# A change to a kernel

A Trainium2 kernel in raw Bass. Each change is traced through the code before it is run; then its result is given, and at the end why.

## The inputs

From the reference program:

~~~python
D_MODEL = 1024
BATCH = 1
SEQ = 512
DEPTH = 1
CHUNK = 64
QUERY_BLOCK = 2 * CHUNK
SB_HEADS = 8
SB_HEAD_DIM = 64
SB_WIDTH = SB_HEADS * SB_HEAD_DIM
CONV_GROUPS = 8
CONV_WIDTH = D_MODEL // 2
CONV_K = 3
N_BRANCHES = 2
IN_WIDTH = 3 * SB_WIDTH + 3 * CONV_WIDTH + N_BRANCHES * D_MODEL
PEER_HEADS = 8
PEER_QUERY_DIM = 256
PEER_HALF = PEER_QUERY_DIM // 2
N_KEYS = 128
N_EXPERTS = N_KEYS * N_KEYS
PEER_TOPK = 16
PEER_TOKEN_BLOCK = 128
RMS_EPS = 1e-6
kernel_name = 'hybrid_stickbreak_shortconv_peer'
_drawn_inputs = setup_inputs
def setup_inputs(seed: int = 0) -> dict:
    key = jax.random.key(seed)
    ks = jax.random.split(key, 16)
    f32 = jnp.float32
    nrm = lambda k, shape, s: jax.random.normal(k, shape, f32) * s
    return {
        'x': nrm(ks[0], (BATCH, SEQ, D_MODEL), 1.0),
        'norm_mix': 1.0 + nrm(ks[1], (DEPTH, D_MODEL), 0.02),
        'w_in': nrm(ks[2], (DEPTH, D_MODEL, IN_WIDTH), D_MODEL ** -0.5),
        'conv_w': nrm(ks[3], (DEPTH, CONV_K, 1, CONV_WIDTH), CONV_K ** -0.5),
        'conv_b': nrm(ks[4], (DEPTH, CONV_WIDTH), 0.01),
        'w_branch_a': nrm(ks[5], (DEPTH, SB_WIDTH, D_MODEL), SB_WIDTH ** -0.5),
        'w_branch_b': nrm(ks[6], (DEPTH, CONV_WIDTH, D_MODEL), CONV_WIDTH ** -0.5),
        'w_out': nrm(ks[7], (DEPTH, D_MODEL, D_MODEL), D_MODEL ** -0.5),
        'norm_ffn': 1.0 + nrm(ks[8], (DEPTH, D_MODEL), 0.02),
        'w_q': nrm(ks[9], (DEPTH, D_MODEL, PEER_HEADS * PEER_QUERY_DIM), D_MODEL ** -0.5),
        'sub_keys': nrm(ks[10], (DEPTH, PEER_HEADS, 2, N_KEYS, PEER_HALF), PEER_HALF ** -0.5),
        'expert_u': nrm(ks[11], (DEPTH, N_EXPERTS, D_MODEL), D_MODEL ** -0.5),
        'expert_v': nrm(ks[12], (DEPTH, N_EXPERTS, D_MODEL), PEER_HEADS ** -0.5),
        'final_norm': 1.0 + nrm(ks[13], (D_MODEL,), 0.02),
    }
def setup_inputs(seed=0):
    import zlib
    import numpy as np
    out = dict(_drawn_inputs(seed))
    spreads = {}
    factors = {'conv_b': 4.98, 'final_norm': 7.535, 'norm_ffn': 2.675}
    for name, (base, spread) in spreads.items():
        noise = np.random.default_rng([zlib.crc32(name.encode()), seed]).standard_normal(out[name].shape)
        drawn = base * np.exp(spread * noise) if base else spread * noise
        out[name] = __import__('jax').numpy.asarray(drawn.astype(out[name].dtype))
    for name, factor in factors.items():
        out[name] = (out[name] * factor).astype(out[name].dtype)
    return out
~~~

## The kernel

This version passes the check below. Parts that the changes do not touch are left out, as marked.

~~~python
from contextlib import ExitStack
import numpy as np
import concourse.bass as bass
from concourse import mybir
F = mybir.dt.float32
R = mybir.dt.float32r
U32 = mybir.dt.uint32
ALU = mybir.AluOpType
ACT = mybir.ActivationFunctionType
X = mybir.AxisListType.X
ds = bass.ds
P = 128
T = 512
D = 1024
NB = T // P
C = D // P
# ... lines 17 to 22 left out
KEYS = 128
# ... lines 24 to 29 left out
PRIMED = 1
# ... lines 31 to 36 left out
DB = NB - 1
DT = DB * P
SPARSE = NB - 1
SLOTS = HEADS * TOPK
STEPS = KEYS
# ... lines 42 to 45 left out
    def put(self, name, kb, shape, dt=F):
        return self.nc.alloc_sbuf_tensor_at(name, shape, dt, offset=self.base + int(kb * KB))
def mix_program(nc, sem, psum, m, a, acc, sT, const, u_raw, u_in, u_view, score, rank, gain, st):
    ident, iota, tri, ones, causal, gap, vecs = (const[k] for k in (
        "ident", "iota", "tri", "ones", "causal", "gap", "vecs"))
    xh, xl = sT
# ... lines 52 to 58 left out
    raw = [m.put(f"raw{i}", 116 + 4 * i, [P, C, P]) for i in range(3)]
# ... lines 60 to 90 left out
    S = {n: sem(n) for n in (
        "rows_in key_in sq_done var_ready root_ready xn_ready vec_T vec_in xT_full xT_hi xT_lo "
        "vT_full v_ready z_full z_copied abs_done soft_done sp_ready sp_hi sp_lo t_full "
        "t_used arg_ready att_ready av_full av_hi av_lo cv_y cv_hi cv_lo "
        "mg_sum mg_hi mg_lo oT_full x_added sum_consts xn_more scales "
        "key_T key_ready s_full s_out gain_in consts vchain vmax conv wcol made raw_b").split()}
# ... lines 97 to 109 left out
    with nc.Block() as block:
        @block.sync
        def _(sp_):
# ... lines 113 to 122 left out
            def load(slot, r, src):
                sp_.wait_ge(S["rows_in"], 64)
                sp_.wait_ge(w_lo[slot], r + PRIMED)
                n = src.shape[1]
                sp_.dma_start(raw[slot][:, 0:n, :], src).then_inc(raw_in[slot], 16)
# ... lines 128 to 180 left out
        def _(pe):
# ... lines 182 to 326 left out
            def score_list(slot, i):
                pe.wait_ge(taken[slot], i + (L4 + C // 2 + 1))
                pe.wait_ge(S["s_out"], i * 2 + PRIMED)
                at = slice(i * 2 + slot, i * 2 + slot + 1) if isinstance(i, int) else ds(i * 2 + slot, 1)
# ... lines 331 to 345 left out
        def _(act):
# ... lines 347 to 356 left out
            def norm_hi(first, gain):
                for c in range(C):
                    act.wait_ge(S["xT_full"], first + c + 1)
                    nc.scalar.activation(xh[:, c, :], nb_ring[c % 4][:], ACT.Copy,
                                         scale=vecs[:, gain + c:gain + c + 1]).then_inc(S["xT_hi"], 1)
# ... lines 362 to 366 left out
            def softplus(p, e):
                act.wait_ge(S["abs_done"], p * 2 + e + 1)
                nc.scalar.activation(sp[:, e, :], sp[:, e, :], ACT.Exp, scale=-1.0).then_inc(S["soft_done"], 1)
                act.wait_ge(S["soft_done"], p * 4 + 2 * e + 1)
                nc.scalar.activation(sp[:, e, :], sp[:, e, :], ACT.Ln, bias=1.0).then_inc(S["soft_done"], 1)
            def softplus_hi(p, e):
                act.wait_ge(S["sp_ready"], p * 2 + e + 1)
                nc.scalar.activation(sph[:, e, :], sp[:, e, :], ACT.Copy).then_inc(S["sp_hi"], 1)
# ... lines 375 to 377 left out
            def attention_hi(p):
                act.wait_ge(S["av_full"], p + 1)
                nc.scalar.activation(ath[:, ds(p, 1), :] if not isinstance(p, int) else ath[:, p:p + 1, :],
                                     av[:], ACT.Copy).then_inc(S["av_hi"], 1)
            def take(slot, r, out, func=ACT.Copy, scale=1.0):
                act.wait_ge(tile_done[slot], r + 1)
                nc.scalar.activation(out, pj[slot][:], func, scale=scale).then_inc(taken[slot], 1)
            def high(slot, r):
                act.wait_ge(raw_in[slot], r * 16 + 16)
                act.wait_ge(tile_done[slot], r)
                nc.scalar.activation(wh[slot][:], raw[slot][:], ACT.Copy).then_inc(w_hi[slot], 1)
# ... lines 389 to 401 left out
            def conv_hi(t):
                at = slice(t, t + 1) if isinstance(t, int) else ds(t, 1)
                act.wait_ge(S["cv_y"], t + 1)
                nc.scalar.activation(cvh[:, at, :], cy[:].unsqueeze(1), ACT.Copy).then_inc(S["cv_hi"], 1)
# ... lines 406 to 433 left out
            def gated(r, c, before=None):
# ... lines 435 to 449 left out
                at = slice(c, c + 1) if isinstance(c, int) else ds(c, 1)
                act.wait_ge(S["mg_sum"], c + 1)
                nc.scalar.activation(mgh[:, at, :], ga[:].unsqueeze(1), ACT.Copy).then_inc(S["mg_hi"], 1)
# ... lines 453 to 456 left out
            def take_keys(g):
                act.wait_ge(S["key_T"], g + 1)
                nc.scalar.activation(keyT[:, 4 * g:4 * g + 4, :], zt[1 + g % 2][:], ACT.Copy).then_inc(S["key_ready"], 1)
# ... lines 460 to 491 left out
        def _(dve):
# ... lines 493 to 497 left out
            def normed(first):
# ... lines 499 to 503 left out
                nc.vector.tensor_scalar(var, ss[:, 0, :], 1.0 / D, EPS, ALU.mult, ALU.add).then_inc(S["var_ready"], 1)
                dve.wait_ge(S["root_ready"], first + 1)
# ... lines 506 to 509 left out
                nc.vector.tensor_tensor(rs, rs, tmp, ALU.mult).then_inc(S["scales"], 1)
                dve.wait_ge(S["scales"], first + 1)
                for b in range(NB // 2):
                    nc.vector.tensor_scalar(xn[:, b, :], acc[:, b, :], rs[:, b:b + 1], None,
                                            ALU.mult).then_inc(S["xn_ready"], 1)
            def norm_lo(first, gain):
                for c in range(C):
                    dve.wait_ge(S["xT_hi"], first + c + 1)
                    nc.vector.scalar_tensor_tensor(xl[:, c, :], nb_ring[c % 4][:], vecs[:, gain + c:gain + c + 1],
                                                   xh[:, c, :].bitcast(F), ALU.mult,
                                                   ALU.subtract).then_inc(S["xT_lo"], 1)
# ... lines 521 to 538 left out
            def soft(p, e):
                dve.wait_ge(S["soft_done"], p * 4 + 2 * e + 2)
                nc.vector.scalar_tensor_tensor(sp[:, e, :], z[:, e, :], 0.0, sp[:, e, :], ALU.max,
                                               ALU.add).then_inc(S["vmax"], 1)
# ... lines 543 to 546 left out
            def soft_lo(p, e):
                dve.wait_ge(S["sp_hi"], p * 2 + e + 1)
                nc.vector.tensor_tensor(spl[:, e, :], sp[:, e, :], sph[:, e, :].bitcast(F), ALU.subtract).then_inc(S["sp_lo"], 1)
# ... lines 550 to 560 left out
            def attention_lo(p):
                dve.wait_ge(S["av_hi"], p + 1)
                at = slice(p, p + 1) if isinstance(p, int) else ds(p, 1)
                nc.vector.tensor_tensor(atl[:, at, :], av[:].unsqueeze(1), ath[:, at, :].bitcast(F),
                                        ALU.subtract).then_inc(S["av_lo"], 1)
            wcol = m.put("wcol", 198.5, [P, 4])
            def convolve(t):
                def step(n, ins):
                    ins.then_inc(S["conv"], 1)
                    dve.wait_ge(S["conv"], t * 3 + n)
                cols = vecs[:, 16:32].rearrange("p (k t) -> p k t", k=4)
                at = slice(t, t + 1) if isinstance(t, int) else ds(t, 1)
                nc.vector.tensor_copy(wcol[:].unsqueeze(2), cols[:, :, at]).then_inc(S["wcol"], 1)
# ... lines 574 to 576 left out
                nc.vector.tensor_tensor(cz[:, 2:2 + T], pj[2][:], cc[:], ALU.mult).then_inc(taken[2], 1)
# ... lines 578 to 581 left out
                nc.vector.tensor_tensor(cy[:], cy[:], cb[:], ALU.mult).then_inc(S["cv_y"], 1)
                dve.wait_ge(S["cv_hi"], t + 1)
                nc.vector.tensor_tensor(cvl[:, at, :], cy[:].unsqueeze(1), cvh[:, at, :].bitcast(F),
                                        ALU.subtract).then_inc(S["cv_lo"], 1)
# ... lines 586 to 602 left out
            with dve.Fori(0, C) as c:
# ... lines 604 to 606 left out
                nc.vector.tensor_tensor(ga[:], ga[:], pj[2][:], ALU.mult).then_inc(taken[2], 1)
                dve.wait_ge(taken[2], c + (PAIRS + CT + 1))
                nc.vector.tensor_tensor(ga[:], ga[:], gb[:], ALU.add).then_inc(S["mg_sum"], 1)
                dve.wait_ge(S["mg_hi"], c + 1)
                nc.vector.tensor_tensor(mgl[:, ds(c, 1), :], ga[:].unsqueeze(1), mgh[:, ds(c, 1), :].bitcast(F),
                                        ALU.subtract).then_inc(S["mg_lo"], 1)
            with dve.Fori(0, C) as c:
                dve.wait_ge(S["oT_full"], c + 1 + PRIMED)
                part = acc[:, :, ds(c * P, P)]
                nc.vector.tensor_tensor(part, part, tp[:].rearrange("p (b f) -> p b f", b=NB),
                                        ALU.add).then_inc(S["x_added"], 1)
# ... lines 618 to 631 left out
def rank_stage(nc, sem, m, score):
    left = m.put("left", 168, [P, 2, 2, KEYS])
# ... lines 634 to 639 left out
    ranked = sem("ranked")
    EACH = 33
    best8, rest8 = slice(0, 8), slice(8, 16)
    flat_c, flat_l = (t[:].rearrange("p u x y -> p u (x y)") for t in (cand, cleft))
    def rank(dve, g, k):
# ... lines 645 to 651 left out
        v, n0 = nc.vector, EACH * g
        parts = [(i, q, score[:, b, 2 * h + q, :], picks[:, s, h, 2 + q, :]) for i, (b, h, s) in enumerate(of) for q in range(2)]
        bests = [best[:, s, h, :] for b, h, s in of]
        if k == 0:
            for i, q, row, _ in parts:
                v.max(top[:, i, q, best8], row).then_inc(ranked, 1)
        elif k == 1:
            dve.wait_ge(ranked, n0 + 4)
            for i, q, row, place in parts:
                v.max_index(place[:, best8], top[:, i, q, best8], row).then_inc(ranked, 1)
        elif k == 2:
            for i, q, row, _ in parts:
                v.match_replace(left[:, i, q, :], top[:, i, q, best8], row, NEG).then_inc(ranked, 1)
        elif k == 3:
            dve.wait_ge(ranked, n0 + 12)
            for i, q, _, _ in parts:
                v.max(top[:, i, q, rest8], left[:, i, q, :]).then_inc(ranked, 1)
        elif k == 4:
            dve.wait_ge(ranked, n0 + 16)
            for i, q, _, place in parts:
                v.max_index(place[:, rest8], top[:, i, q, rest8], left[:, i, q, :]).then_inc(ranked, 1)
        elif k == 5:
            v.tensor_tensor(cand[:], top[:, :, 0, :].unsqueeze(3).broadcast_to([P, 2, TOPK, TOPK]),
                            top[:, :, 1, :].unsqueeze(2).broadcast_to([P, 2, TOPK, TOPK]), ALU.add).then_inc(ranked, 1)
        elif k == 6:
            dve.wait_ge(ranked, n0 + 21)
            for i in range(2):
                v.max(bests[i][:, best8], flat_c[:, i, :]).then_inc(ranked, 1)
        elif k == 7:
            dve.wait_ge(ranked, n0 + 23)
# ... lines 682 to 686 left out
        elif k == 9:
            dve.wait_ge(ranked, n0 + 25)
            for i in range(2):
                v.max(bests[i][:, rest8], flat_l[:, i, :]).then_inc(ranked, 1)
        elif k == 10:
            dve.wait_ge(ranked, n0 + 29)
            for i in range(2):
                v.max_index(pos[:, i, rest8], bests[i][:, rest8], flat_l[:, i, :]).then_inc(ranked, 1)
        elif k == 11:
            dve.wait_ge(ranked, n0 + 31)
            v.tensor_single_scalar(both_picks[:, :, 0, :], pos[:], 4, ALU.logical_shift_right).then_inc(ranked, 1)
            v.tensor_single_scalar(both_picks[:, :, 1, :], pos[:], TOPK - 1, ALU.bitwise_and).then_inc(ranked, 1)
# ... lines 699 to 714 stand in the diff
    return SLOTS + (n - 127) * SLOTS // (2 * ROUNDS)
def ring_plan():
# ... lines 717 to 719 left out
        before = users.setdefault(k, [])
# ... lines 721 to 724 left out
def experts_program(nc, sem, psum, m, a, acc, sT, const, score, rank_of, gain, st, hd, gd, raw, u_in, u_view, out):
    rank, ranked, EACH, best, picks = rank_of
    ident, iota = const["ident"], const["iota"]
    xh, xl = sT
    uh = [m.put(f"uh{i}", 84 + 4 * i, [P, C, P], R) for i in range(2)]
# ... lines 730 to 736 stand in the diff
    pick_f = m.put("pick_f", 56, [P, 2, HEADS, 2, TOPK])
    eq = [m.put(f"eq{i}", 76 + 4 * i, [P, HEADS * TOPK // 2, TOPK]) for i in range(2)]
    selT = m.put("selT", 180, [P, 2, DT])
    gate_hi = m.put("gate_hi", 183, [P, DT], R)
    gate_lo = m.put("gate_lo", 184.5, [P, DT])
# ... lines 742 to 747 left out
    ring = [m.put(f"ring{i}", kb, [P, D]) for i, kb in enumerate((187.75, 191.75, 195.75, 199.75, 203.75, 104, 180))]
    v_raw = [m.put(f"v_raw{i}", 52 + 16 * i, [P, G4, D]) for i in range(2)]
    vh = [m.put(f"vh{i}", kb, [P, G4, D], R) for i, kb in enumerate((112, 84))]
    vl = [m.put(f"vl{i}", kb, [P, G4, D], R) for i, kb in enumerate((128, 16))]
    dh = [m.put(f"dh{i}", kb, [P, G4, DT]) for i, kb in enumerate((144, 168))]
    dg = [m.put(f"dg{i}", kb, [P, DT // 32, G4, 32]) for i, kb in enumerate((150, 174))]
    wh = [m.put(f"dwh{i}", kb, [P, G4, DT], R) for i, kb in enumerate((156, 32))]
    wl = [m.put(f"dwl{i}", kb, [P, G4, DT], R) for i, kb in enumerate((162, 38))]
# ... lines 756 to 768 stand in the diff
    row_in = [sem(f"row_in{i}") for i in range(RING_D)]
    v_in, dg_in, dh_in, v_hi, v_lo, w_f, w_hi, w_lo, mm_done = (
# ... lines 771 to 777 stand in the diff
    HALF = STEPS // 2
    ORDER = {SPARSE: 0, 0: 1, 1: 2, 2: 3}
    with nc.Block() as block:
        @block.sync
        def _(sp_):
            for free in (*ut_full, *u_mm, *h_done, *g_full, S["g_evac"], S["g_sum"], *v_lo, *w_lo):
# ... lines 784 to 792 stand in the diff
            def load_acts(s, at):
                sp_.dma_start(dh[s][:].rearrange("p j t -> p (j t)").unsqueeze(1), hg[:, at, :]).then_inc(dh_in[s], 16)
# ... lines 795 to 815 stand in the diff
            for s in range(2):
                sp_.wait_ge(h_out[s], (HALF + PRIMED) * 16)
            with sp_.Fori(1, ROUNDS) as r:
                for s in range(2):
                    sp_.wait_ge(w_lo[s], r + PRIMED)
                    load_acts(s, ds(r * 2 + s, 1))
                    load_gates(s, ds(r * 2 + s, 1))
                    sp_.wait_ge(v_lo[s], r + PRIMED)
                    load_rows(s, ds(r * 2 + s, 1))
            for n, b in enumerate((SPARSE, *range(DB))):
                sp_.wait_ge(Z["normed"], n + 1)
                sp_.dma_start(out[0, b * P:(b + 1) * P, :], acc[:, b, :]).then_inc(Z["out"], 16)
# ... lines 828 to 893 stand in the diff
                                                    v[s][:, j, half * T:(half + 1) * T],
                                                    start=(first and j == 0 and n == 0),
                                                    stop=(final and j == G4 - 1 and n == 2))
                    if final:
# ... lines 898 to 906 stand in the diff
                for s in range(2):
                    down(s, r)
# ... lines 909 to 911 left out
        def _(act):
            def high(n):
# ... lines 914 to 920 stand in the diff
                act.wait_ge(h_out[s], r * 16 + PRIMED * 16)
                nc.scalar.activation(hb[s][:], zb[s][:, 0:DT], ACT.Gelu).then_inc(h_done[s], 1)
                act.wait_ge(h_done[s], r + 1 + PRIMED)
                act.dma_start(hv[:, r:r + 1, s, :], hb[s][:].unsqueeze(1)).then_inc(h_out[s], 16)
            def floats(b):
                act.wait_ge(ranked, EACH * {SPARSE: 8, 1: 12, 2: 16}[b])
                at = slice(0, 2) if b == SPARSE else slice(b - 1, b)
                nc.scalar.activation(pick_f[:, at], picks[:, at, :, 2:4, :], ACT.Copy).then_inc(S["picks_f"], 1)
            def exps(*blocks):
# ... lines 930 to 932 left out
                    act.wait_ge(S["exp_in"], ORDER[b] + 1)
                    nc.scalar.activation(gates, gates, ACT.Exp).then_inc(S["exp_out"], 1)
# ... lines 935 to 953 stand in the diff
                act.wait_ge(v_in[s], r * 16 + 16)
                nc.scalar.activation(vh[s][:], v_raw[s][:], ACT.Copy).then_inc(v_hi[s], 1)
            def weights_hi(s, r):
                act.wait_ge(w_f[s], r + 1)
                nc.scalar.activation(wh[s][:], dh[s][:], ACT.Copy).then_inc(w_hi[s], 1)
            high(0)
# ... lines 960 to 965 stand in the diff
                for b in (1, 2):
                    if n == FIRST + EVERY * b - 9:
                        floats(b)
                if n == 6:
                    exps(SPARSE, 0)
# ... lines 971 to 982 stand in the diff
                if n == STEPS - 2:
                    weights_hi(0, 0)
# ... lines 985 to 993 left out
            def norm(n, b):
                nc.scalar.activation(psum[:, 6 * T:8 * T], acc[:, b, :], ACT.Square, accum_out=ss[:, b:b + 1]).then_inc(Z["sq"], 1)
# ... lines 996 to 1000 left out
            for b in range(DB):
# ... lines 1002 to 1004 left out
        def _(pool):
            tables = a["expert_u"][0], a["expert_v"][0]
            def fetch(x):
# ... lines 1008 to 1010 left out
                if k == 5:
                    pool.wait_ge(ut_full[1], HALF + PRIMED)
# ... lines 1013 to 1016 left out
            def keys(b, p):
                half, q = slice(p // 2 * 4, p // 2 * 4 + 4), p % 2
                pool.wait_ge(S["picks_f"], {SPARSE: 1, 0: 1, 1: 2, 2: 3}[b])
                pool.wait_ge(S["eq_hot"], ORDER[b] * 4 + p + 1)
# ... lines 1021 to 1039 stand in the diff
                        keys(b, 2 * (n - n0))
                        keys(b, 2 * (n - n0) + 1)
                if n == 6:
                    pool.wait_ge(S["index_ready"], 1)
                    for x in range(RING):
                        fetch(x)
# ... lines 1046 to 1055 stand in the diff
        def _(dve):
# ... lines 1057 to 1063 stand in the diff
                of = picks[:, 0 if b == SPARSE or b == 1 else 1, half, q, :].unsqueeze(3)
                if p == 0:
                    dve.wait_ge(ranked, EACH * {SPARSE: 8, 0: 8, 1: 12, 2: 16}[b])
                if ORDER[b] * 4 + p >= 2:
                    dve.wait_ge(S["found"], ORDER[b] * 4 + p - 1)
                nc.vector.tensor_tensor(
                    eq[p % 2][:].rearrange("p (h k) x -> p h k x", h=HEADS // 2), of.broadcast_to([P, HEADS // 2, TOPK, TOPK]),
                    iota[:, 0:TOPK].unsqueeze(1).unsqueeze(1).broadcast_to([P, HEADS // 2, TOPK, TOPK]),
                    ALU.is_equal).then_inc(S["eq_hot"], 1)
            def found(b, p):
                half, q = slice(p // 2 * 64, p // 2 * 64 + 64), p % 2
                dve.wait_ge(S["eq_key"], ORDER[b] * 4 + p + 1)
                nc.vector.tensor_reduce(sel[:, ORDER[b] % 2, q, half], eq[p % 2][:], X, ALU.add).then_inc(S["found"], 1)
            def address():
                dve.wait_ge(S["found"], 4)
                nc.vector.scalar_tensor_tensor(index[:], sel[:, 0, 0, :], float(KEYS), sel[:, 0, 1, :], ALU.mult,
                                               ALU.add).then_inc(S["index_ready"], 1)
            def gate_in(b):
                gates = sel[:, ORDER[b] % 2, 2, :].rearrange("p (h k) -> p h k", h=HEADS)
                of = best[:, 0 if b == SPARSE or b == 1 else 1]
                nc.vector.tensor_tensor(gates, of, of[:, :, 0:1].broadcast_to([P, HEADS, TOPK]), ALU.subtract).then_inc(S["exp_in"], 1)
            def gate_out(b):
# ... lines 1086 to 1088 left out
                nc.vector.tensor_reduce(total[:, 0, :], gates, X, ALU.add).then_inc(S["gate_norm"], 1)
# ... lines 1090 to 1093 left out
                scaled = nc.vector.tensor_tensor(to, gates, total[:, 1, :].unsqueeze(2).broadcast_to([P, HEADS, TOPK]), ALU.mult)
                if b != SPARSE:
                    dve.wait_ge(S["found"], 4 * n + 4)
                    scaled.then_inc(S["sel_ready"], 1)
                else:
                    scaled.then_inc(S["weighed"], 1)
# ... lines 1100 to 1121 stand in the diff
                k = x % SLOTS
                dve.wait_ge(row_in[slot], uses * 16)
                if x < SLOTS:
                    nc.vector.scalar_tensor_tensor(at, at, 1.0, x3, ALU.mult, ALU.mult,
                                                   accum_out=dots[:, k:k + 1]).then_inc(S["row_used"], 1)
                else:
                    if x > SLOTS:
                        dve.wait_ge(S["row_used"], x)
                    nc.vector.scalar_tensor_tensor(acc3, at, weight[:, k:k + 1], acc3, ALU.mult, ALU.add).then_inc(S["row_used"], 1)
            def rows_lo(s, r):
                dve.wait_ge(v_hi[s], r + 1)
                nc.vector.tensor_tensor(vl[s][:], v_raw[s][:], vh[s][:].bitcast(F), ALU.subtract).then_inc(v_lo[s], 1)
            def weights_lo(s, r):
                dve.wait_ge(w_hi[s], r + 1)
                nc.vector.tensor_tensor(wl[s][:], dh[s][:], wh[s][:].bitcast(F), ALU.subtract).then_inc(w_lo[s], 1)
            def weights(s, r):
# ... lines 1138 to 1140 left out
                nc.vector.tensor_tensor(w, w, dg[s][:].rearrange("p b j n -> p j b n"), ALU.mult).then_inc(w_f[s], 1)
            for n in range(STEPS):
# ... lines 1143 to 1146 left out
                elif n == 3:
                    nc.vector.scalar_tensor_tensor(x3, acc3, st[:, 3, SPARSE:SPARSE + 1], gain[:].rearrange("p (c f) -> p c f", c=C),
                                                   ALU.mult, ALU.mult).then_inc(S["x3_ready"], 1)
# ... lines 1150 to 1174 left out
                for b in (1, 2):
                    t = n - (FIRST + EVERY * b - 34)
# ... lines 1177 to 1189 left out
                        found(b, 3)
                    elif t == 32:
                        gate_out(b)
# ... lines 1193 to 1199 stand in the diff
                    weights(0, 0)
                if n == STEPS - 2:
                    rows_lo(0, 0)
            weights_lo(0, 0)
            for z in range(1, 2 * ROUNDS):
                weights(z % 2, z // 2)
                rows_lo(z % 2, z // 2)
                weights_lo(z % 2, z // 2)
                if z == 1:
                    dve.wait_ge(S["dot_act"], 1)
                    dve.wait_ge(S["weighed"], 1)
                    nc.vector.tensor_tensor(weight[:], dots[:], gate3[:], ALU.mult).then_inc(S["weighed"], 1)
# ... lines 1212 to 1221 left out
            def norm_out(n, b):
                va, r, t = (x[:, b:b + 1] for x in (var, rs, tmp))
                dve.wait_ge(Z["sq"], n + 1)
                nc.vector.tensor_scalar(va, ss[:, b:b + 1], 1.0 / D, EPS, ALU.mult, ALU.add).then_inc(Z["var"], 1)
                dve.wait_ge(Z["root"], n + 1)
                chain(nc.vector.reciprocal(r, r))
                chain(nc.vector.tensor_tensor(t, r, r, ALU.mult))
                chain(nc.vector.tensor_tensor(t, t, va, ALU.mult))
                chain(nc.vector.tensor_scalar(t, t, -0.5, 1.5, ALU.mult, ALU.add))
                chain(nc.vector.tensor_tensor(r, r, t, ALU.mult))
                nc.vector.scalar_tensor_tensor(acc[:, b, :], acc[:, b, :], r, fnorm[:], ALU.mult,
                                               ALU.mult).then_inc(Z["normed"], 1)
            dve.wait_ge(Z["fn_in"], 16)
            norm_out(0, SPARSE)
            for k in range(2 * DB):
                if k % 2 == 0 and k:
                    norm_out(k // 2, k // 2 - 1)
                b, half = k // 2, k % 2
                dve.wait_ge(Z["sum_full"], k + 1)
                part = acc[:, b, half * T:(half + 1) * T]
                nc.vector.tensor_tensor(part, part, sums[k], ALU.add).then_inc(Z["added"], 1)
            norm_out(DB, DB - 1)
def layer(nc, a, out):
    ctx = ExitStack()
    with ctx:
        def sem(name):
            return ctx.enter_context(nc.semaphore(name))
        psum = ctx.enter_context(nc.psum_tensor("psum", [P, 8 * T], F))
        banks = [psum[:, i * T:(i + 1) * T] for i in range(8)]
        m = Map(nc, (nc.sbuf_base + 63) // 64 * 64)
        acc = m.put("acc", 0, [P, NB, D])
        sT = m.put("xTh", 16, [P, C, T], R), m.put("xTl", 32, [P, C, T], R)
        const = {n: m.put(n, 48 + i / 2, [P, P])
                 for i, n in enumerate(("ident", "iota", "tri", "ones", "causal", "gap"))}
        const["vecs"] = m.put("vecs", 51, [P, 32])
        score = m.put("score", 52, [P, NB, LISTS, KEYS])
        st = m.put("st", 198, [P, 5, NB])
# ... lines 1259 to 1266 stand in the diff
        experts_program(nc, sem, psum, m, a, acc, sT, const, score, rank_of, gain, st, hd, gd, u_raw, u_in, u_view, out)
_INS = ["x", "norm_mix", "w_in", "conv_w", "conv_b", "w_branch_a", "w_branch_b", "w_out", "norm_ffn", "w_q",
        "sub_keys", "expert_u", "expert_v", "final_norm"]
def kernel(**inputs):
# ... lines 1271 to 1278 left out
    out = nc.dram_tensor("out_0", (1, T, D), F, kind="ExternalOutput").ap()
# ... lines 1280 to 1282 left out
~~~

## The check

Each version is built for the chip and then run in the instruction-level simulator with its race detector on. The run must end, and the outputs must be finite and agree with the reference within bounds. A version can fail by a data race, a semaphore race, a deadlock, NaN or inf, wrong values, a read of memory that it has not written, or a refusal by the build. The simulator fills memory that was never written with NaN and refuses most reads of bytes that still belong to an earlier tile.

## Change 1, to the kernel above

~~~diff
--- before.py
+++ after.py
@@ -699,16 +699,16 @@
     return rank, ranked, EACH, best, picks
 G4 = 4
 ROUNDS = KEYS // G4 // 2
-FIRST, EVERY = 12, 34
+FIRST, EVERY = 12, 36
 EACH_BLOCK = P // 8
 BATCHES = DT // 8
 def hot_step(k):
     return FIRST + EVERY * (k // EACH_BLOCK) + 2 * (k % EACH_BLOCK) + 2
 HOT = {hot_step(k): k for k in range(BATCHES)}
-EVAC = {hot_step(k) + 1: k for k in range(BATCHES)}
-GATHER = {hot_step(k) + 3: k for k in range(BATCHES)}
+SPREAD = {hot_step(k) + 2 + h: 2 * k + h for k in range(BATCHES) for h in range(2)}
+GATHER = {hot_step(k) + 3 + h: 2 * k + h for k in range(BATCHES) for h in range(2)}
 SEND = {hot_step(4 * q + 3) + 4: q for q in range(BATCHES // 4)}
-PACE = ((8, 12, 4), (12, 36, 6), (36, 46, 10), (46, 70, 6), (70, 80, 10), (80, 114, 51), (114, 128, 41))
+PACE = ((8, 14, 6), (14, 38, 18), (38, 50, 15), (50, 74, 18), (74, 128, 71))
 def rows_done(n):
     if n < 128:
         return sum(rows * min(max(0, n + 1 - a), b - a) // (b - a) for a, b, rows in PACE)
@@ -730,7 +730,7 @@
     ul = [m.put(f"ul{i}", 92 + 4 * i, [P, C, P], R) for i in range(2)]
     hb = [m.put(f"hb{i}", 108 + 1.5 * i, [P, DT]) for i in range(2)]
     grid = m.put("grid", 112, [P, KEYS, 32])
-    parts = [m.put(f"parts{i}", 128 + 8 * i, [P, 8, 2, KEYS]) for i in range(2)]
+    parts = [m.put(f"parts{i}", 128 + 4 * i, [P, 4, 2, KEYS]) for i in range(2)]
     hot = [m.put(f"hot{i}", 144 + 12 * i, [P, 8, 3, KEYS], R) for i in range(2)]
     sel = m.put("sel", 52, [P, 2, 3, HEADS * TOPK])
     total = m.put("total", 55, [P, 2, HEADS])
@@ -756,13 +756,13 @@
     fnorm = m.put("fnorm", 100, [P, D])
     fst = m.put("fst", 44, [P, 4, NB])
     ss, var, rs, tmp = (fst[:, i, :] for i in range(4))
-    utp = psum[:, 0:2 * T]
+    utp = psum[:, 0:2 * T], psum[:, 6 * T:8 * T]
     zb = [psum[:, (4 + i) * T:(5 + i) * T] for i in range(2)]
-    gp = [psum[:, i * T:(i + 1) * T] for i in (6, 7, 2, 3)]
+    gp = psum[:, 2 * T:4 * T]
     sums = [psum[:, i * T:(i + 1) * T] for i in range(2 * DB)]
-    ut_full, ut_hi, ut_lo, u_mm, h_done, h_out, hot_ready, hot_key, g_full = (
+    ut_full, ut_hi, ut_lo, u_mm, h_done, h_out, hot_ready, hot_hi, hot_lo, g_full = (
         [sem(f"{n}{i}") for i in range(2)] for n in (
-            "ut_full", "ut_hi", "ut_lo", "u_mm", "h_done", "h_out", "hot_ready", "hot_key", "g_full"))
+            "ut_full", "ut_hi", "ut_lo", "u_mm", "h_done", "h_out", "hot_ready", "hot_hi", "hot_lo", "g_full"))
     S = {n: sem(n) for n in (
         "picks_f eq_hot eq_key found index_ready exp_in exp_out gate_norm sel_ready selT_full selT_in gate_split hot_eq "
         "g_evac g_sum g_out x3_ready row_used dot_act weighed").split()}
@@ -771,7 +771,7 @@
         [sem(f"d_{n}{i}") for i in range(2)] for n in ("v_in", "g_in", "h_in", "v_hi", "v_lo", "w_f", "w_hi", "w_lo", "mm_done"))
     Z = {n: sem("d_" + n) for n in "fn_in sum_full sq root vchain normed out var added".split()}
     hv = hd.rearrange("i (r s) t -> i r s t", s=2)
-    uv = u_view.rearrange("i (r s) d -> i r s d", s=2)
+    uv = u_view.rearrange("i (r s) d -> i r s d", s=4)
     vv = a["expert_v"][0].rearrange("(i r j) d -> i r (j d)", r=KEYS // G4, j=G4)
     hg = hd.rearrange("i (r j) t -> i r (j t)", j=G4)
     gv = gd.rearrange("b i (r x) -> i b r x", x=G4 * 32)
@@ -784,9 +784,9 @@
                 sp_.sem_inc(free, PRIMED)
             for free in (*h_out, S["g_out"]):
                 sp_.sem_inc(free, PRIMED * 16)
-            def load(r):
-                for s in range(2):
-                    sp_.wait_ge(ut_full[s], r + PRIMED)
+            def load(r, buffers=range(4)):
+                for s in buffers:
+                    sp_.wait_ge(ut_full[s % 2], r * 2 + s // 2)
                     sp_.dma_start(raw[s][:].unsqueeze(1), uv[:, ds(r, 1), s, :]).then_inc(u_in[s], 16)
             def load_rows(s, at):
                 sp_.dma_start(v_raw[s][:].rearrange("p j d -> p (j d)").unsqueeze(1), vv[:, at, :]).then_inc(v_in[s], 16)
@@ -795,21 +795,20 @@
             def load_gates(s, at):
                 sp_.dma_start(dg[s][:].rearrange("p b j n -> p b (j n)"),
                               gv[:, :, at, :].rearrange("p b o x -> p b (o x)")).then_inc(dg_in[s], 16)
-            with sp_.Fori(1, HALF - 8) as r:
+            load(0, range(2, 4))
+            with sp_.Fori(1, 24) as r:
                 load(r)
             sp_.wait_ge(S["selT_full"], DB)
             load_rows(0, slice(0, 1))
-            with sp_.Fori(HALF - 8, HALF - 6) as r:
+            with sp_.Fori(24, 27) as r:
                 load(r)
             load_rows(1, slice(1, 2))
-            with sp_.Fori(HALF - 6, HALF - 3) as r:
+            with sp_.Fori(27, STEPS // 4) as r:
                 load(r)
             sp_.wait_ge(S["g_out"], (DT // 32 + PRIMED) * 16)
             for s in range(2):
                 load_acts(s, slice(s, s + 1))
                 load_gates(s, slice(s, s + 1))
-            with sp_.Fori(HALF - 3, HALF) as r:
-                load(r)
             for s in range(2):
                 sp_.wait_ge(ut_full[s], HALF + PRIMED)
             sp_.dma_start(fnorm[:], a["final_norm"].unsqueeze(0).broadcast_to([P, D])).then_inc(Z["fn_in"], 16)
@@ -828,66 +827,67 @@
             sp_.wait_ge(Z["out"], NB * 16)
         @block.tensor
         def _(pe):
-            def transposes(s, r):
-                pe.wait_ge(u_in[s], r * 16 + 16)
-                pe.wait_ge(ut_lo[1 - s], r + s)
+            def transposes(n, q=0):
+                s = n % 2
+                pe.wait_ge(u_in[n % 4], q * 16 + (n // 4 * 16 + 16))
+                pe.wait_ge(ut_lo[s], q * 2 + n // 2)
                 for c in range(C):
-                    last = nc.tensor.transpose(utp[:, c * P:(c + 1) * P], raw[s][:, c * P:(c + 1) * P], ident[:])
+                    last = nc.tensor.transpose(utp[s][:, c * P:(c + 1) * P], raw[n % 4][:, c * P:(c + 1) * P], ident[:])
                 last.then_inc(ut_full[s], 1)
-            def products(s, r):
-                pe.wait_ge(ut_lo[s], r + 1)
-                pe.wait_ge(h_done[s], r + PRIMED)
+            def products(n, q=0):
+                s = n % 2
+                pe.wait_ge(ut_lo[s], q * 2 + (n // 2 + 1))
+                pe.wait_ge(h_done[s], q * 2 + (n // 2 + PRIMED))
                 for c in range(C):
-                    for n, (w, x) in enumerate(((uh, xh), (uh, xl), (ul, xh))):
+                    for i, (w, x) in enumerate(((uh, xh), (uh, xl), (ul, xh))):
                         last = nc.tensor.matmul(zb[s][:, 0:DT], w[s][:, c, :], x[:, c, 0:DT],
-                                                start=(c == 0 and n == 0), stop=(c == C - 1 and n == 2))
+                                                start=(c == 0 and i == 0), stop=(c == C - 1 and i == 2))
                 last.then_inc(u_mm[s], 1)
-            def step(s, r, ahead=True):
-                if ahead:
-                    transposes(1 - s, r + s)
-                products(s, r)
+            def step(n, q=0):
+                transposes(n + 1, q)
+                products(n, q)
             def turn(b):
                 pe.wait_ge(S["sel_ready"], b + 1)
-                pe.wait_ge(S["g_evac"], b * (P // 8) + PRIMED)
-                for n, bank in enumerate((gp[0][:, 0:P], gp[0][:, P:2 * P], gp[1][:, 0:P])):
+                pe.wait_ge(S["g_evac"], b * (P // 4) + PRIMED)
+                for n, bank in enumerate((gp[:, 0:P], gp[:, P:2 * P], gp[:, T:T + P])):
                     last = nc.tensor.transpose(bank, sel[:, ORDER[b] % 2, n, :], ident[:])
                 last.then_inc(S["selT_full"], 1)
-            def spread(s, r, k):
-                pe.wait_ge(hot_ready[s], r + 1)
-                pe.wait_ge(hot_key[s], r + 1)
-                pe.wait_ge(S["g_evac"], k + PRIMED)
-                for n in range(8):
-                    last = nc.tensor.matmul(gp[n // 2][:, n % 2 * 2 * P:(n % 2 + 1) * 2 * P], hot[s][:, n, 0, :],
-                                            hot[s][:, n, 1:3, :].rearrange("p g k -> p (g k)"), start=True, stop=True)
+            def spread(x, q=0):
+                s, half = x // 2 % 2, x % 2
+                if half == 0:
+                    pe.wait_ge(hot_ready[s], q + (x // 4 + 1))
+                    pe.wait_ge(hot_hi[s], q + (x // 4 + 1))
+                    pe.wait_ge(hot_lo[s], q + (x // 4 + 1))
+                pe.wait_ge(S["g_evac"], q * 4 + (x + PRIMED))
+                for n in range(4):
+                    at = 4 * half + n
+                    last = nc.tensor.matmul(gp[:, n * 2 * P:(n + 1) * 2 * P], hot[s][:, at, 0, :],
+                                            hot[s][:, at, 1:3, :].rearrange("p g k -> p (g k)"), start=True, stop=True)
                 last.then_inc(g_full[s], 1)
-            for c in range(C):
-                if c == 0:
-                    pe.wait_ge(u_in[0], 16)
-                last = nc.tensor.transpose(utp[:, c * P:(c + 1) * P], raw[0][:, c * P:(c + 1) * P], ident[:])
-            last.then_inc(ut_full[0], 1)
-            with pe.Fori(0, FIRST // 2) as r:
-                for s in range(2):
-                    step(s, r)
+            transposes(0)
+            with pe.Fori(0, FIRST // 4) as q:
+                for n in range(4):
+                    step(n, q)
             for b in range(DB):
-                r0 = (FIRST + EVERY * b) // 2
-                step(0, r0)
+                n0 = FIRST + EVERY * b
+                step(n0)
                 turn(b)
-                step(1, r0)
-                with pe.Fori(b * 4, b * 4 + 4) as q:
-                    for j in range(4):
-                        for s in range(2):
-                            step(s, q * 4 + (FIRST // 2 + b + 1 + j))
-                        spread(j % 2, q * 2 + j // 2, q * 4 + j)
-            with pe.Fori((FIRST + EVERY * DB) // 2, HALF - 1) as r:
-                for s in range(2):
-                    step(s, r)
-            step(0, HALF - 1)
-            step(1, HALF - 1, ahead=False)
+                for n in range(n0 + 1, n0 + 4):
+                    step(n)
+                with pe.Fori(0, 8) as q:
+                    for n in range(4):
+                        step(n0 + 4 + n, q)
+                        spread(32 * b + n, q)
+            for n in range(FIRST + EVERY * DB, STEPS - 1):
+                step(n)
+            products(STEPS - 1)
             def down(s, r, first=False, final=False):
                 pe.wait_ge(v_lo[s], r + 1 + PRIMED)
                 pe.wait_ge(w_lo[s], r + 1 + PRIMED)
                 for k in range(2 * DB):
                     b, half = k // 2, k % 2
+                    if first and k >= 4:
+                        pe.wait_ge(h_done[k - 4], HALF + PRIMED)
                     for j in range(G4):
                         for n, (w, v) in enumerate(((wh, vh), (wh, vl), (wl, vh))):
                             last = nc.tensor.matmul(sums[k], w[s][:, j, b * P:(b + 1) * P],
@@ -898,9 +898,7 @@
                         last.then_inc(Z["sum_full"], 1)
                 if not final:
                     last.then_inc(mm_done[s], 1)
-            pe.wait_ge(S["g_evac"], BATCHES + PRIMED)
-            for s in range(2):
-                pe.wait_ge(h_done[s], HALF + PRIMED)
+            pe.wait_ge(S["g_evac"], 2 * BATCHES + PRIMED)
             down(0, 0, first=True)
             down(1, 0)
             with pe.Fori(1, ROUNDS - 1) as r:
@@ -914,7 +912,7 @@
                 s, r = n % 2, n // 2
                 act.wait_ge(ut_full[s], r + 1 + PRIMED)
                 act.wait_ge(u_mm[s], r + PRIMED)
-                nc.scalar.activation(uh[s][:].rearrange("p c f -> p (c f)"), utp, ACT.Copy).then_inc(ut_hi[s], 1)
+                nc.scalar.activation(uh[s][:].rearrange("p c f -> p (c f)"), utp[s], ACT.Copy).then_inc(ut_hi[s], 1)
             def gelu(n):
                 s, r = n % 2, n // 2
                 act.wait_ge(u_mm[s], r + 1 + PRIMED)
@@ -935,19 +933,24 @@
                 nc.scalar.preload_act_table_set("gelu_and_others")
             def keep(b):
                 act.wait_ge(S["selT_full"], b + 1)
-                nc.scalar.activation(selT[:, :, b * P:(b + 1) * P], gp[0][:, 0:2 * P].rearrange("p (q t) -> p q t", q=2),
+                nc.scalar.activation(selT[:, :, b * P:(b + 1) * P], gp[:, 0:2 * P].rearrange("p (q t) -> p q t", q=2),
                                      ACT.Copy).then_inc(S["selT_in"], 1)
-            def evac(k):
+            def hi(k):
                 s = k % 2
-                act.wait_ge(g_full[s], k // 2 + 1 + PRIMED)
-                if k >= 2:
-                    act.wait_ge(S["g_sum"], k - 1 + PRIMED)
-                for g in range(4):
-                    last = nc.scalar.activation(parts[s][:, 2 * g:2 * g + 2].rearrange("p n g k -> p (n g k)"),
-                                                gp[g], ACT.Copy)
-                last.then_inc(S["g_evac"], 1)
+                act.wait_ge(S["hot_eq"], k + 1)
+                for n in range(8):
+                    t = 8 * k + n
+                    last = nc.scalar.activation(hot[s][:, n, 1, :], hot[s][:, n, 2, :].bitcast(F), ACT.Copy,
+                                                scale=gate_hi[:, t:t + 1].bitcast(F))
+                last.then_inc(hot_hi[s], 1)
+            def evac(x):
+                k, half = x // 2, x % 2
+                act.wait_ge(g_full[k % 2], k // 2 * 2 + half + 1 + PRIMED)
+                if x >= 2:
+                    act.wait_ge(S["g_sum"], x - 1 + PRIMED)
+                nc.scalar.activation(parts[half][:].rearrange("p n g k -> p (n g k)"), gp, ACT.Copy).then_inc(S["g_evac"], 1)
             def send(q):
-                act.wait_ge(S["g_sum"], 4 * q + 4 + PRIMED)
+                act.wait_ge(S["g_sum"], 8 * q + 8 + PRIMED)
                 act.dma_start(gd[:, :, :].rearrange("b p x -> p b x")[:, q:q + 1, :],
                               grid[:].rearrange("p j n -> p (j n)").unsqueeze(1)).then_inc(S["g_out"], 16)
             def rows_hi(s, r):
@@ -960,6 +963,10 @@
             for n in range(STEPS):
                 if n + 1 < STEPS:
                     high(n + 1)
+                if n in SEND:
+                    send(SEND[n])
+                if n in HOT:
+                    hi(HOT[n])
                 gelu(n)
                 if n == 2:
                     floats(SPARSE)
@@ -971,12 +978,10 @@
                 for b in (1, 2):
                     if n == FIRST + EVERY * b - 4:
                         exps(b)
-                if n in EVAC:
-                    evac(EVAC[n])
+                if n in SPREAD:
+                    evac(SPREAD[n])
                 if n - FIRST in range(0, EVERY * DB, EVERY):
                     keep((n - FIRST) // EVERY)
-                if n in SEND:
-                    send(SEND[n])
                 if n == STEPS - 4:
                     act.wait_ge(S["g_out"], (DT // 32 + PRIMED) * 16)
                     rows_hi(0, 0)
@@ -1021,19 +1026,19 @@
                 view = eq[p % 2][:].rearrange("p (h k) x -> p h k x", h=HEADS // 2)
                 of = pick_f[:, 0 if b == SPARSE or b == 1 else 1, half, q, :].unsqueeze(2)
                 nc.gpsimd.tensor_tensor(view, view, of.broadcast_to([P, HEADS // 2, TOPK, TOPK]), ALU.mult).then_inc(S["eq_key"], 1)
-            def hot_lo(k):
+            def lo(k):
                 s = k % 2
-                pool.wait_ge(hot_ready[s], k // 2 + 1)
+                pool.wait_ge(hot_hi[s], k // 2 + 1)
                 low_ = hot[s][:, :, 2, :]
                 nc.gpsimd.tensor_tensor(low_, low_.bitcast(F), gate_lo[:, 8 * k:8 * k + 8].unsqueeze(2).broadcast_to([P, 8, KEYS]),
-                                        ALU.mult).then_inc(hot_key[s], 1)
-            def gather(k):
-                n0 = k % 4 * 8
-                pool.wait_ge(S["g_evac"], k + 1 + PRIMED)
-                if k % 4 == 0 and k:
-                    pool.wait_ge(S["g_out"], (k // 4 + PRIMED) * 16)
-                nc.gpsimd.tensor_tensor(grid[:, :, n0:n0 + 8].rearrange("p k n -> p n k"), parts[k % 2][:, :, 0, :],
-                                        parts[k % 2][:, :, 1, :], ALU.add).then_inc(S["g_sum"], 1)
+                                        ALU.mult).then_inc(hot_lo[s], 1)
+            def gather(x):
+                n0 = x % 8 * 4
+                pool.wait_ge(S["g_evac"], x + 1 + PRIMED)
+                if x % 8 == 0 and x:
+                    pool.wait_ge(S["g_out"], (x // 8 + PRIMED) * 16)
+                nc.gpsimd.tensor_tensor(grid[:, :, n0:n0 + 4].rearrange("p k n -> p n k"), parts[x % 2][:, :, 0, :],
+                                        parts[x % 2][:, :, 1, :], ALU.add).then_inc(S["g_sum"], 1)
             for n in range(STEPS):
                 for b, n0 in ((SPARSE, 3), (0, 7), (1, FIRST + EVERY - 8), (2, FIRST + 2 * EVERY - 8)):
                     if n in (n0, n0 + 1):
@@ -1046,10 +1051,10 @@
                 elif n > 6:
                     for x in range(RING + rows_done(n - 2), RING + rows_done(n - 1)):
                         fetch(x)
-                if n in HOT:
-                    hot_lo(HOT[n])
                 if n in GATHER:
                     gather(GATHER[n])
+                if n in HOT:
+                    lo(HOT[n])
             for x in range(RING + rows_done(126), 2 * SLOTS):
                 fetch(x)
         @block.vector
@@ -1057,7 +1062,7 @@
             def low(n):
                 s, r = n % 2, n // 2
                 dve.wait_ge(ut_hi[s], r + 1)
-                nc.vector.tensor_tensor(ul[s][:].rearrange("p c f -> p (c f)"), utp,
+                nc.vector.tensor_tensor(ul[s][:].rearrange("p c f -> p (c f)"), utp[s],
                                         uh[s][:].rearrange("p c f -> p (c f)").bitcast(F), ALU.subtract).then_inc(ut_lo[s], 1)
             def places(b, p):
                 half, q = slice(p // 2 * 4, p // 2 * 4 + 4), p % 2
@@ -1100,22 +1105,19 @@
             def split_gates(b):
                 cols = slice(b * P, (b + 1) * P)
                 dve.wait_ge(S["selT_full"], b + 1)
-                nc.vector.tensor_copy(gate_hi[:, cols], gp[1][:, 0:P]).then_inc(S["gate_split"], 1)
+                nc.vector.tensor_copy(gate_hi[:, cols], gp[:, T:T + P]).then_inc(S["gate_split"], 1)
                 dve.wait_ge(S["gate_split"], 2 * b + 1)
-                nc.vector.tensor_tensor(gate_lo[:, cols], gp[1][:, 0:P], gate_hi[:, cols].bitcast(F), ALU.subtract).then_inc(S["gate_split"], 1)
+                nc.vector.tensor_tensor(gate_lo[:, cols], gp[:, T:T + P], gate_hi[:, cols].bitcast(F), ALU.subtract).then_inc(S["gate_split"], 1)
                 dve.wait_ge(S["gate_split"], 2 * b + 2)
                 dve.wait_ge(S["selT_in"], b + 1)
-            def hot_hi(k):
+            def one_hots(k):
                 s, cols = k % 2, slice(8 * k, 8 * k + 8)
-                one, hi, low_ = (hot[s][:, :, i, :] for i in range(3))
                 keys_ = iota[:].unsqueeze(1).broadcast_to([P, 8, KEYS])
-                dve.wait_ge(g_full[s], k // 2 + PRIMED)
-                nc.vector.tensor_tensor(low_, selT[:, 1, cols].unsqueeze(2).broadcast_to([P, 8, KEYS]), keys_,
+                dve.wait_ge(g_full[s], k // 2 * 2 + PRIMED)
+                nc.vector.tensor_tensor(hot[s][:, :, 2, :], selT[:, 1, cols].unsqueeze(2).broadcast_to([P, 8, KEYS]), keys_,
                                         ALU.is_equal).then_inc(S["hot_eq"], 1)
-                nc.vector.tensor_tensor(one, selT[:, 0, cols].unsqueeze(2).broadcast_to([P, 8, KEYS]), keys_, ALU.is_equal)
-                dve.wait_ge(S["hot_eq"], k + 1)
-                nc.vector.tensor_tensor(hi, low_.bitcast(F), gate_hi[:, cols].bitcast(F).unsqueeze(2).broadcast_to([P, 8, KEYS]),
-                                        ALU.mult).then_inc(hot_ready[s], 1)
+                nc.vector.tensor_tensor(hot[s][:, :, 0, :], selT[:, 0, cols].unsqueeze(2).broadcast_to([P, 8, KEYS]), keys_,
+                                        ALU.is_equal).then_inc(hot_ready[s], 1)
             def row(x):
                 slot, _, uses = PLAN[x]
                 at = ring[slot][:].rearrange("p (c f) -> p c f", c=C)
@@ -1193,7 +1195,7 @@
                 if n - FIRST - 1 in range(0, EVERY * DB, EVERY):
                     split_gates((n - FIRST - 1) // EVERY)
                 if n in HOT:
-                    hot_hi(HOT[n])
+                    one_hots(HOT[n])
                 for x in range(rows_done(n - 1), rows_done(n)):
                     row(x)
                 if n == STEPS - 3:
@@ -1259,8 +1261,8 @@
         gain = m.put("gain", 203.75, [P, D])
         hd = nc.dram_tensor("expert_act", (P, KEYS, DT), F).ap()
         gd = nc.dram_tensor("expert_gate", (DT // 32, P, KEYS * 32), F).ap()
-        u_raw = [m.put(f"u_raw{i}", 100 + 4 * i, [P, D]) for i in range(2)]
-        u_in = [sem(f"u_in{i}") for i in range(2)]
+        u_raw = [m.put(f"u_raw{i}", kb, [P, D]) for i, kb in enumerate((100, 104, 136, 140))]
+        u_in = [sem(f"u_in{i}") for i in range(4)]
         u_view = a["expert_u"][0].rearrange("(i j) d -> i j d", j=KEYS)
         rank_of = rank_stage(nc, sem, m, score)
         mix_program(nc, sem, banks, m, a, acc, sT, const, u_raw, u_in, u_view, score, rank_of[0], gain, st)
~~~

### Trace

1. Hunks in order.
- Schedule: EVERY becomes 36, EVAC becomes SPREAD, GATHER works on half batches, PACE changes.
- SBUF: `parts` shrinks to 4 KiB each at 128 and 132. `u_raw` gains buffers at 136 and 140, with `u_in` of 4.
- PSUM: `utp` becomes banks 0-1 and 6-7; `gp` becomes banks 2-3.
- Semaphores: `hot_key` becomes `hot_hi` and `hot_lo`.
- Sync: `load` runs over four buffers and all rounds finish before the `g_out` wait.
- PE: `transposes`, `products` and `step` are indexed by step, `spread` by half batch. `down` waits `h_done` only at k >= 4 in its first call.
- ACT: new `hi`, halved `evac`, `send` moved earlier.
- Pool: `lo` and halved `gather`, with `gather` now first.
- DVE: `one_hots` writes only the two equality planes.

2. Space. `[P,4,2,KEYS]` fp32 is 4096 bytes, so `parts` holds 128-136 KiB; the new `u_raw` hold 136-144 and `hot` starts at 144. No overlap among live tiles here. `vl[0]` (128-144) comes back in step 9.

3. Expert loads. Buffer s, round r holds n = 4r+s, and its predecessor is n-4. Transposes of n-4 bring `ut_full[s%2]` to (2(r-1)+s//2+1)+PRIMED = 2r+s//2, exactly the wait `r * 2 + s // 2`. First: `load(0, range(2, 4))` waits for 1, met by priming. Middle: r=24, s=3 waits 49, which is n=95 after n=95-4=91 (46th odd transpose, plus 1 is 47)? Recount: s//2 = 1, so the wait is 49. The odd n up to 95 number 48; n for r=24, s=3 is 99, its predecessor is 95, and 48+1 = 49. Agreed. Last: r=31. `u_in[n%4]` is awaited at 16(n//4+1). Buffers 0 and 1 of round 0 are filled in the mix program, on lines left out; the printed code only shows `load(0)` skipping them.

4. Transposes and PSUM. `transposes(n)` waits `ut_lo[s]` at n//2: that many `low` calls of that parity are finished, so `utp[s]` has been read by `high` and `low`. At n=0 and 1 the wait is 0; `high(slot, r)` in the mix program likewise waits `tile_done[slot], r`, and 0 is trivially met. In the loop at `n0 + 4 + n`, q adds 16 to `u_in` and 2 to `ut_lo`, right for four steps. `products` waits `ut_lo` n//2+1 and `h_done` n//2+PRIMED, so `zb[s]` has been read by gelu n-2. Trips: 3 loops cover steps 0-11; each block covers 4+32 = 36; the tail covers 120-126; `products(127)` ends. Each trip of the loops takes four steps, so the buffer index stays right.

5. Does `spread` get complete operands? k = x//2 and s = k%2. The waits on `hot_ready`, `hot_hi`, `hot_lo` are x//4+1 = k//2+1, all three planes' producers. Half 1 follows on the same queue. `g_evac >= x+PRIMED` means x evacuations are done, so banks 2-3 are free. The four matmuls write 256 columns each, two per bank; each is a single start/stop group. The Trainium skill's PSUM page says a start clears bits, not data, so the neighbour's finished result survives.

6. Are the hot planes ordered? `one_hots(k)` waits `g_full[s] >= k//2*2+PRIMED`: k=2 waits 3, i.e. both halves of batch 0. The DVE then writes plane 2 and increments `hot_eq`; `hi` waits `hot_eq >= k+1`, reads plane 2 and writes plane 1, inheriting the g_full order. `lo` waits `hot_hi`, carried by the last of eight activations; the skill's PSUM page gives ScalarE a strict FIFO. Only then does Pool overwrite plane 2. `gate_hi` reaches ACT because DVE waited on `gate_split` before `one_hots`. A [P,1] scale on a Copy is what `norm_hi` also uses. The value is one-hot times gate, unchanged.

7. Evacuation. x=0 waits `g_full[0]` 2; x=1 waits 3; x=4 (k=2) waits 4; x=95 (k=47) waits 46+1+1+1 = 49, equal to 48 spreads plus priming. `parts[half]` reuse waits `g_sum >= x-1+PRIMED`, gather x-2. `gather` puts 4 tokens at x%8*4 and takes the `g_out` wait at each x%8 == 0 but x=0; `send(q)` waits 8q+9. Twelve sends match `DT // 32`.

8. Can the moved `send` deadlock? For q=0 it stands at ACT step 24, after `high(25)`; gather 7 is at Pool step 24, needing evac 7 at ACT step 23. No cycle. For q=2, at step 40, gather 23 stands behind `keys(1,0)` and `keys(1,1)`, since 12+36-8 = 40. Those need DVE `places` at t=26 or earlier. DVE step 40 needs no `high` beyond `high(41)`, issued before the send. The placing lines are left out; `keys` at t=26 pairs with them by the same offset as before. `one_hots(13)` needs spreads of batch 11, the last after PE step 39. `hi(k)` at ACT n needs DVE step n, which needs no `high` beyond `high(n+1)`, already issued.

9. Does `vl[0]`, 128-144, hit the new `u_raw[2]` and `u_raw[3]`? `rows_lo(0, 0)` runs at the end of DVE step 126; the last read is `transposes(127)`, inside PE `step(126)`. DVE must have run `low(127)` first. The calls to `low` are on left-out lines, but `products(126)` runs after `transposes(127)` and ACT issues `high(n + 1)` at step n; if `low` keeps that pairing, `low(127)` waits `ut_hi`, which follows `ut_full`. `parts` is finished through `g_out`.

10. Reuse at the end. `down` writes banks 0-1 after `v_lo`, later than `low(126)` on DVE; banks 2-3 after `2 * BATCHES` evacuations; banks 4-5 after each `h_done`. Banks 6-7 are written by the final Square on ACT, which has already waited on `w_f` from DVE past `low(127)`. `ring[5]` at 104 waits for every odd transpose; the wait for `ring[6]` over `selT` and `gate_hi` (left-out lines 1008-1010 and 1013-1016) is not visible.

11. Turn, `keep` and `split_gates`: `turn(b)` waits 32b+1 evacuations; `keep` reads bank 2 and `split_gates` bank 3. The next spread is held by `hot_ready`, which DVE raises after `selT_in` and its own copies. PACE sums 6+18+15+18+71 = 128 = SLOTS.

12. Forecast. No printed line breaks an order or a count. The riskiest new access is ACT's read and write of the `hot` planes between DVE and Pool, closed by `act.wait_ge(S["hot_eq"], k + 1)` and `pool.wait_ge(hot_hi[s], k // 2 + 1)`. The remaining doubt is the unseen `low` calls and the `ring[6]` wait. A pass is expected.

Verdict before the run: it passes the check (chance of passing: 75 in 100).

### Result

The version failed with a data race.

~~~text
RaceCondition: Single-core race (core 0)
WRITE(vl0_2454) without proper synchronization with prior op READ(u_raw3_65) which is PE instruction #6579, but this WRITE is only synchronized with PE instructions through #6554.
Prior Instruction I-4113 :  PE Matmult wait:S[ut_lo1]>=63 out=[dt.float32@psum_set+3072:[[4096, 128], [1, 128]]] in=[dt.float32@ident_52_set:[[128, 128], [1, 128]], dt.float32@u_raw3_65_set:[[1024, 128], [1, 128]]] start_tensor_calc=True stop_tensor_calc=True is_transpose=True tile_size=(128, 128) tile_position=(0, 0) 
Current Instruction I-9130 : DVE TensorTensor wait:S[d_v_hi0]>=1 out=[dt.float32r@vl0_2454_set:[[4096, 128], [1, 4096]]] in=[dt.float32@v_raw0_2450_set:[[4096, 128], [1, 4096]], dt.float32@vh0_2452_set:[[4096, 128], [1, 4096]]] op=AluOpType.subtract  update:S[d_v_lo0]++1
~~~

## Trying a fix

DVE's `rows_lo(0, 0)` writes `vl0`, 128-144 KiB, over `u_raw3` at 140-144, without being ordered after PE #6579, which reads it. Its `ut_lo1` wait of 63 is that of `transposes(127)`. `products(125)` holds 24 matmuls, so #6554 is likely the end of `transposes(126)` and #6579 the first transpose of 127. At DVE step 126 only `low(126)` has therefore likely run, not `low(127)` as step 9 supposed. The `d_v_hi0` wait reaches back only to ACT step 124. The change set this off by placing the fourth buffer at 140. The write needs all odd transposes finished: 64 plus `PRIMED`, or `HALF + PRIMED`, on `ut_full[1]`. A wait before this first call rests on printed producers; `u_raw2` is last read by `transposes(126)`, and `ring[5]` and `fnorm` already wait for full counts.

~~~diff
--- before.py
+++ after.py
@@ -1202,4 +1202,5 @@
                     weights(0, 0)
                 if n == STEPS - 2:
+                    dve.wait_ge(ut_full[1], HALF + PRIMED)
                     rows_lo(0, 0)
             weights_lo(0, 0)
~~~

The last odd transpose raises `ut_full[1]` to 65, so the new wait puts every read of `u_raw3` before the `vl0` write. No cycle is visible: `transposes(127)` needs `low(125)`, the load of round 31, which precedes the `g_out` wait on sync, and earlier products needing `gelu(123)`. No space or count changes. The remaining risk is a hidden later race, chiefly the left-out guard of `ring[6]` over `gate_hi`, which ACT now reads. Chance of passing: 85 in 100.

The patched version passed the check.

The pass bears out that the missing order was before the first `rows_lo(0, 0)`; the patched version was not run on a chip. The wait cures the fault and keeps the whole change. It gives up the overlap of that write with `transposes(127)`, which was unsafe. The call could also stand after the step loop, where a left-out `low(127)` would likely cover it.

## Why change 1 failed

Before the change, among the printed expert-stage tiles only `parts` lay in these bytes ahead of `vl[0]`, and ACT's `g_out` wait before `rows_hi` covered its readers.

On hardware the result can be wrong (not run): the Trainium skill's architecture page says engines run in parallel and unsynced access to the same memory is a real hazard, so key 127's expert rows could be overwritten before they are transposed.

The trace in hindsight. Step 9 reached the exact overlap and readers but closed it on a condition: "if `low` keeps that pairing, `low(127)` waits `ut_hi`". It took DVE to run one step ahead, as ACT does with `high(n + 1)`.

The printed code spoke against that. ACT has `high(0)` before its loop; DVE goes from the end of `weights` straight to `for n in range(STEPS):` with no `low(0)`. `rows_lo` itself prints one wait, `v_hi`. The other reuses of the raw buffers print the missing wait: `sp_.wait_ge(ut_full[s], HALF + PRIMED)` before `fnorm` at 100, and `pool.wait_ge(ut_full[1], HALF + PRIMED)` for the ring slot at 104.

Step 2 deferred the overlap correctly. Step 12 did list the unseen `low` calls as a remaining doubt, beside the `ring[6]` wait, but it named the `hot` planes as the riskiest access. Its sentence "No printed line breaks an order or a count" was false, since `rows_lo(0, 0)` had no wait, its own or inherited, that covered `transposes(127)`. The calls of `low` stand on left-out lines, so that `low(127)` comes after this write is inferred from the message. The patched version supplies one. In step 11, "32b+1 evacuations" is 32b evacuations plus the priming.

To carry over. When a change places a buffer inside the bytes of a later tile, find the old buffer's last accesses and follow the waits from that very trip to the new write, directly or through other engines; a pairing assumed from another engine does not close it.
